# A change to a kernel

A Trainium2 kernel in Tile. Each change is traced through the code before it is run; then its result is given, and at the end why.

## The inputs

From the reference program:

~~~python
D_MODEL = 1024
BATCH = 1
SEQ = 1024
DEPTH = 1
D_PLE = 256
CONV_WIDTH = 4
NORM_EPS = 1e-6
RG_WIDTH = D_MODEL // 2
RG_BLOCKS = 8
RG_BLOCK = RG_WIDTH // RG_BLOCKS
RG_C = 8.0
GDN_HEADS = 8
GDN_DK = 128
GDN_DV = 128
GDN_KEY = GDN_HEADS * GDN_DK
GDN_VAL = GDN_HEADS * GDN_DV
GDN_CHUNK = 64
S5_WIDTH = D_MODEL // 2
S5_GROUP = 16
S5_GROUPS = S5_WIDTH // S5_GROUP
S5_STATE = 64
D_MIX = RG_WIDTH + GDN_VAL + S5_WIDTH
N_IN = 2 * RG_WIDTH + 2 * GDN_KEY + 2 * GDN_VAL + 2 * GDN_HEADS + 2 * S5_WIDTH
kernel_name = 'hymba_style_rglru_gdn_s5_hybrid'
_first_inputs = setup_inputs
_narrow_inputs = setup_inputs
~~~

The reference program's inputs, by name, type and shape:

~~~text
x: float32 [1, 1024, 1024]
p: float32 [1, 1, 1024, 256]
norm_g: float32 [1, 1024]
w_in: float32 [1, 1024, 6160]
rg_conv_w: float32 [1, 4, 512]
rg_conv_b: float32 [1, 512]
rg_w_a: float32 [1, 8, 64, 64]
rg_b_a: float32 [1, 512]
rg_w_x: float32 [1, 8, 64, 64]
rg_b_x: float32 [1, 512]
rg_lambda: float32 [1, 512]
gdn_conv_w: float32 [1, 4, 3072]
gdn_a_log: float32 [1, 8]
gdn_dt_bias: float32 [1, 8]
gdn_norm_g: float32 [1, 128]
s5_a_re: float32 [1, 32, 64]
s5_a_im: float32 [1, 32, 64]
s5_b_re: float32 [1, 32, 64, 16]
s5_b_im: float32 [1, 32, 64, 16]
s5_c_re: float32 [1, 32, 16, 64]
s5_c_im: float32 [1, 32, 16, 64]
s5_d: float32 [1, 512]
s5_log_dt: float32 [1, 32]
s5_w_glu: float32 [1, 512, 512]
s5_b_glu: float32 [1, 512]
w_out: float32 [1, 2048, 1024]
ple_norm_g: float32 [1, 1024]
ple_w_gate: float32 [1, 1024, 1024]
ple_w_proj: float32 [1, 256, 1024]
final_norm_g: float32 [1024]
~~~

## The kernel

This version passes the check below. Parts that the changes do not touch are left out, as marked.

~~~python
import math
from bisect import insort
from contextlib import ExitStack
from inspect import isgenerator
import numpy as np
import concourse.bacc as bacc
import concourse.bass as bass
import concourse.tile as tile
from concourse import bass_utils, mybir
F32 = mybir.dt.float32
F32R = mybir.dt.float32r
AF = mybir.ActivationFunctionType
ALU = mybir.AluOpType
PSUM = bass.MemoryType.PSUM
DMA = "dma"
# ... lines 16 to 18 left out
P = 128
S = 1024
# ... lines 21 to 24 left out
HEADS = 8
# ... lines 26 to 31 left out
SLOTS = dict(raw=2, cy=1, kT=4, dec=2, AT=3, qT=2, AQ=2, vn=2, sz=2, XT=2, kd=1, on=1, sA=1, sW=1)
class Task:
    def __init__(self, gen, lane, room, ready, prio, after):
        self.gen, self.lane, self.room, self.ready, self.prio, self.after, self.done = gen, lane, room, ready, prio, after, False
        self.name = gen.__name__
class Trunk:
# ... lines 38 to 42 left out
    def __init__(self, tc, ins, out):
        self.tc, self.nc, self.i, self.out = tc, tc.nc, ins, out
        self.tasks, self.count, self.last = [], 0, {}
# ... lines 46 to 52 left out
    def now(self):
        return self.free.get(PE, 0.0)
    def pin(self, ins):
        prev = self.last.get(ins.engine)
# ... lines 57 to 59 left out
        self.last[ins.engine] = ins.name
# ... lines 61 to 93 left out
    def shares_port(self, ins, e, outs):
        tens = [z for z in ins.ins if hasattr(z, "bass_ap") and not (len(z.ap) > 1 and all(m == 1 for _, m in z.ap[1:]) and z is not ins.ins[0])]
# ... lines 96 to 99 left out
    def account(self):
        code = self.nc.cur_bb.bb.instructions
        last = 0.0
        for ins in code[self.seen:]:
# ... lines 104 to 112 left out
            ready = 0.0
            for w, t, r in acc:
                m = self.mem.get(t.name)
                if m is None:
                    m = self.mem[t.name] = {}
                    if hasattr(t, "tag"):
                        old = self.tags.setdefault(t.tag, [])
                        b = t.tag_meta.bufs
                        if len(old) >= b:
                            ready = max(ready, sorted(max(self.mem[z].values(), default=0.0) for z in old)[-b])
# ... lines 123 to 128 left out
                for (u, ww, a0, a1, b0, b1), end in m.items():
                    if (w != ww or w and a1 > 1) and a0 < p1 and p0 < a1 and b0 < f1 and f0 < b1:
                        ready = max(ready, end + self.lag(u, unit))
            n = 1
            for _, z in outs[0].ap[1:]:
                n *= z
            port = e in self.port and self.shares_port(ins, e, outs)
            if unit == DMA:
                q0, q1 = self.queue.get(e, (-9.0, 0.0))
                start = max(q1, ready + 1.3, q0 + 0.47)
                end = start + max(0.06, n * outs[0].ap[0][1] * 4 / 359e3)
                self.queue[e] = start, end
            else:
                start = max(self.free.get(e, 0.0), ready)
# ... lines 143 to 147 left out
                if e == PE:
                    if start - self.now > 1.9:
# ... lines 150 to 162 left out
            last = max(last, end + (0.91 if unit == DMA else 0.25))
        self.seen = len(code)
        self.late = max(self.late, last)
        return last
# ... lines 167 to 175 left out
    def ps(self, pool, shape, reads=1):
        t = pool.tile(shape, F32, name=self.names[pool])
        self.open[t.name] = [pool, reads]
        return t
    def room(self, pool, n=1):
        return sum(p is pool for p, _ in self.open.values()) + n <= self.bufs[pool]
    def spawn(self, gen, lane, after=(), room=None, prio=None):
        t = Task(gen, lane, room, self.account(), self.PRIO.get(gen.__name__, 0) if prio is None else prio, tuple(after))
# ... lines 184 to 186 left out
    def step(self, t):
        self.account()
        self.late = 0.0
        for a in t.after:
            t.ready = max(t.ready, a.ready)
        t.after = ()
        try:
            y = next(t.gen)
            if isinstance(y, tuple):
                t.lane, t.room = y
            else:
                t.lane, t.room = y or t.lane, None
        except StopIteration:
            t.done = True
            self.tasks.remove(t)
        self.account()
        t.ready = max(t.ready, self.late)
    def when(self, t):
        if not all(a.done for a in t.after):
            return None
        if t.room is not None and not (t.room() if callable(t.room) else self.room(t.room)):
            return None
        ready = max([t.ready] + [a.ready for a in t.after])
        e = {"v": DVE, "a": ACT, "g": POOL}.get(t.lane)
        return ready if e is None else max(ready, self.free.get(e, 0.0) - self.AHEAD[math.ceil(t.prio) + 1])
    def tick(self):
        self.account()
        side, go = 1, True
        while go:
            go = False
            for t in list(self.tasks):
# ... lines 218 to 220 left out
                if w is not None and w <= self.now:
# ... lines 222 to 225 left out
    def wait(self, cond):
        while not cond():
            self.tick()
            if not cond():
                self.free[PE] = max(self.now, min(z for z in map(self.when, self.tasks) if z is not None))
    def need(self, *tasks):
        self.wait(lambda: all(t.done for t in tasks))
    def slot(self, tag, shape, name, dtype=F32):
        return self.wk.tile(shape, dtype, name=name, tag=tag, bufs=SLOTS[tag])
# ... lines 235 to 252 left out
    def rsqrt(self, pool, x, n, tag, bufs=2):
# ... lines 254 to 262 left out
        for _ in range(3):
# ... lines 264 to 274 left out
    def rstd_of(self, pool, ss, scale, eps, n, tag, bufs=2):
# ... lines 276 to 294 left out
    def norm_x(self, hpool, sp, startup, key):
# ... lines 296 to 314 left out
        sq = [self.slot(tag, [P, 2, 512], "xsq") for tag in ("cy", "kd")]
        tots = []
        def squares(half, sums):
            for k in range(KB):
                yield "a", lambda: there[half, k] <= self.now and all(t.done for t in tots[:-1])
# ... lines 320 to 327 left out
        def scale(half, sums):
            yield "pe", lambda: len(sums) == KB - 1 and all(t.done and t.ready <= self.now for t in sums) and self.room(self.psg)
            ss = self.ps(self.psg, [P, 4])
# ... lines 331 to 340 left out
            yield "pe", self.psg
            rb = self.ps(self.psg, [P, 512], KB)
# ... lines 343 to 356 left out
        for half in range(2):
            sums = []
            self.spawn(squares(half, sums), "a", room=lambda half=half: there[half, 0] <= self.now)
            self.spawn(scale(half, sums), "pe", room=lambda sums=sums: len(sums) == KB - 1)
# ... lines 361 to 374 left out
    def take(self, key):
        self.need(self.wtask[key])
# ... lines 377 to 383 left out
    def psum(self):
        self.need(*self.drains[-2:-1])
        return self.psp.tile([P, 512], F32, name="pp")
    def project(self, blk, evac, room=None, then=None):
        whi, wlo = self.take(blk)
        for half in range(2):
# ... lines 390 to 397 left out
            self.drains.append(self.spawn(self.drain(ps, evac, half), "a", self.drains[-1:], room))
            if then:
                then(half)
    def project_conv(self, blk, wconv, bias, act=None, after=()):
# ... lines 402 to 404 left out
        self.rawbusy.append(lambda: all(t.done for t in out))
        y = self.slot("cy", [P, S], "cy")
        busy, out = self.cybusy, []
        def conv(half):
            sl = slice(512 * half, 512 * half + 512)
            yield "a", lambda: all(t.done for t in busy)
# ... lines 411 to 417 left out
            if act:
                yield "a", lambda: all(t.done for t in after)
# ... lines 420 to 428 left out
    def gates(self, pool, keep):
# ... lines 430 to 444 left out
        bT = self.slot("kT", [32, S], "baT")
        for half in range(2):
            sl = slice(512 * half, 512 * half + 512)
            yield "pe", lambda: not self.hleft[half] and self.room(self.psa)
            ps = self.ps(self.psa, [32, 512])
# ... lines 450 to 457 left out
        ps = self.ps(self.psc, [P, NT, 32])
# ... lines 459 to 510 left out
        ps = self.ps(self.psc, [P, 2, 64], 3)
# ... lines 512 to 534 left out
        self.grow = self.dram.tile([HEADS, S], F32, name="grow")
# ... lines 536 to 553 left out
    def rg_setup(self, cp):
        nc = self.nc
        self.rcw = self.load(cp, "rg_conv_w", [P, 4, 4])
        self.rcb = self.load(cp, "rg_conv_b", [P, 4])
        self.least = cp.tile([P, 1], F32, name="least")
        nc.gpsimd.memset(self.least, 1e-30)
        self.rba = self.load(cp, "rg_b_a", [P, 4])
        self.rbx = self.load(cp, "rg_b_x", [P, 4])
# ... lines 562 to 570 left out
    def rg_tile(self, i, after):
        xr, raw, cv = self.project_conv(i, self.rcw[:, i, :], self.rcb[:, i:i + 1])
        box = []
        t = self.spawn(self.rg_post(i, xr, box), "pe", after=cv + after, room=self.psa)
# ... lines 575 to 580 left out
    def rg_post(self, i, xr, box):
# ... lines 582 to 585 left out
        for w in range(2):
            ps = []
            for half in range(2):
                yield "pe", self.psa
                ps.append(self.ps(self.psa, [P, 512]))
# ... lines 591 to 596 left out
        T = self.slot("sz", [P, S], "rT")
# ... lines 598 to 615 left out
        yield "v", lambda: box and box[0].done
# ... lines 617 to 652 left out
    def s5_base(self, keep, pool):
# ... lines 654 to 662 left out
        T = lambda n: small[:, next(free), :]
# ... lines 664 to 666 left out
        dt, _, _ = yield from self.exp_acc(T, ldt)
# ... lines 668 to 745 left out
        for _ in range(3):
# ... lines 747 to 777 left out
    def s5_tables(self, i, pool, tabs):
# ... lines 779 to 781 left out
        gs = slice(8 * i, 8 * i + 8)
        sh = [P, 8, 16]
        w = pool.tile([P, 7] + sh[1:], F32, name="s_w", bufs=1)
        for z, n in enumerate(("s5_b_re", "s5_b_im", "s5_c_re", "s5_c_im")):
            nc.sync.dma_start(out=w[:, z], in_=self.i[n][:, gs, :])
# ... lines 787 to 790 left out
        G = self.slot("kT", [P, 8, 8, 16], "s_G")
        kr, ki = (a[:, gs].unsqueeze(2).to_broadcast(sh) for a in self.s5k)
        Aq, Bq, Ag, Bg = (a[:, gs, :] for a in self.s5p)
# ... lines 794 to 811 left out
        part = self.spawn(part_g(), "v", room=lambda: i == 0 or i - 1 in self.shifted)
        yield
        yield from q
        QT = self.slot("kT", [P, 8, P], "s_QT")
# ... lines 816 to 850 left out
        for q in range(2):
            pool_ = (self.psc, self.pso)[q]
            yield "pe", lambda: part.done and part.ready <= self.now and self.room(pool_)
# ... lines 854 to 861 left out
        v.tensor_tensor(out=Kp[:, :, 0:16], in0=Kp[:, :, 0:16], in1=self.dd[:, gs, :], op=ALU.add)
        tabs.extend((QT, Kp, Gf, C, Sn, R8[:, gs]))
# ... lines 864 to 874 left out
    def s5_gate(self, i):
# ... lines 876 to 884 left out
        self.rawbusy.append(lambda: sv.done)
    def s5_post(self, i, uP, tabs):
# ... lines 887 to 893 left out
        U = self.slot("kd", sh, "s_U")
# ... lines 895 to 910 left out
        for q in range(2):
            yield "pe", lambda: self.room(self.psg) or self.room(self.psa)
            pt = self.ps(self.psg if self.room(self.psg) else self.psa, [P, 4, P], 2)
# ... lines 914 to 946 left out
        for q in range(2):
            yield "pe", lambda: shifted.done and (self.room(self.psg) or self.room(self.psa))
            pt = self.ps(self.psg if self.room(self.psg) else self.psa, [P, 4, P])
# ... lines 950 to 968 left out
    def gdn_setup(self, cp):
        self.gcw = self.load(cp, "gdn_conv_w", [P, 24, 4])
        self.gng = self.load(cp, "gdn_norm_g", [P, 1])
        nc = self.nc
        self.adiag = self.dram.tile([HEADS, 4, NT, 32, 32], F32, name="adiag")
        self.xdiag = self.dram.tile([HEADS, 4, NT, 32, 32], F32, name="xdiag")
        self.decs = 0
        self.hd = [dict() for _ in range(HEADS)]
    def load_dec(self, h):
        yield "d", lambda: self.decs < SLOTS["dec"]
        self.decs += 1
        dec = self.slot("dec", [P, NT, P], "dec")
        self.nc.sync.dma_start(out=dec, in_=self.dec[h].rearrange("p (t i) -> p t i", t=NT))
        return dec
    def k_proj(self, h):
        nc, d = self.nc, self.hd[h]
        kT = d["kT"] = self.slot("kT", [P, S], "kT")
        def act(y, raw, sl):
            nc.scalar.activation(out=kT[:, sl], in_=y[:, sl], func=AF.Silu)
            yield
        y, raw, cv = self.project_conv(16 + h, self.gcw[:, 8 + h, :], None, act, self.posts[:3] if h < 2 else self.posts)
        d["k"] = self.spawn(self.k_post(h, cv), "d", after=cv[:1] + [self.decays[h]] + ([self.hd[h - 3]["levels"]] if h >= 3 else []))
    def sums(self, src, cv):
        nc = self.nc
        ss = self.tiny.tile([P, NT], F32, name="ss", bufs=2)
        for q in range(2):
            yield "pe", lambda: cv[q].done and cv[q].ready <= self.now and self.room(self.psg)
            pt = self.ps(self.psg, [P, 4, P], 4)
            self.transpose4(src, q, pt)
            yield "a"
            for k in range(4):
                nc.scalar.activation(out=pt[:, k, :], in_=pt[:, k, :], func=AF.Square, accum_out=ss[:, 4 * q + k:4 * q + k + 1])
        yield "v"
        return ss
    def products(self, pt, a, b, q):
        for k in range(4):
            sl = slice((4 * q + k) * P, (4 * q + k + 1) * P)
            self.mm(out=pt[:, k, :], lhsT=a[:, sl], rhs=b[:, sl], start=True, stop=True)
    def k_post(self, h, cv):
        nc, d = self.nc, self.hd[h]
        kT = d["kT"]
        hs = slice(h * NT, (h + 1) * NT)
# ... lines 1011 to 1018 stand in the diff
            self.products(pt, kT, kT, q)
            yield "v"
            for k in range(4):
                t = 4 * q + k
                nc.vector.scalar_tensor_tensor(out=AT[:, t, :], in0=pt[:, k, :], scalar=1.0, in1=self.ident,
                                               op0=ALU.mult, op1=ALU.mult, accum_out=ss[:, t:t + 1])
                if k == 1:
                    yield
        nc.vector.tensor_scalar(out=ss, in0=ss, scalar1=EPS, scalar2=None, op0=ALU.add)
        r = yield from self.rsqrt(self.tiny, ss, NT, "kr")
        bp = d["bp"] = self.tiny.tile([P, NT], F32, name="bp", bufs=5)
        nc.vector.tensor_tensor(out=bp, in0=r, in1=r, op=ALU.mult)
        nc.vector.tensor_tensor(out=bp, in0=bp, in1=self.beta[:, hs], op=ALU.mult)
        sk = d["sk"] = self.tiny.tile([P, NT], F32, name="sk", bufs=5)
        nc.vector.tensor_tensor(out=sk, in0=ss, in1=r, op=ALU.mult)
        for q, pt in enumerate(pts):
            yield "v"
            for k in range(4):
                t = 4 * q + k
                nc.vector.scalar_tensor_tensor(out=AT[:, t, :], in0=pt[:, k, :], scalar=bp[:, t:t + 1],
                                               in1=dec[:, t, :], op0=ALU.mult, op1=ALU.mult)
                if k == 1:
                    yield
        self.decs -= 1
        yield "d"
        for b in range(4):
            bs = slice(32 * b, 32 * b + 32)
            nc.sync.dma_start(out=self.adiag[h, b].rearrange("t j i -> j t i"), in_=AT[bs, :, bs])
    def solve(self, h0):
        nc = self.nc
        A = self.slot("sA", [64, 32, 32], "sA")
        nc.sync.dma_start(out=A, in_=self.adiag[h0:h0 + 2].rearrange("h b t j i -> (h b t) j i"))
        W = self.slot("sW", [64, 32, 32], "sW")
        yield "g"
        nc.gpsimd.memset(W, 0.0)
        nc.gpsimd.affine_select(out=W, in_=W, compare_op=ALU.not_equal, fill=1.0, base=0,
                                pattern=[[1, 32], [-1, 32]], channel_multiplier=0)
        tmp = self.gp.tile([64, 256], F32, name="sT", bufs=1)
        e, lane = (nc.gpsimd, "g") if h0 >= SOLVE_G else (nc.vector, "v")
        yield lane
        for j in range(31):
# ... lines 1060 to 1068 left out
    def q_proj(self, h):
        nc, d = self.nc, self.hd[h]
# ... lines 1071 to 1074 left out
        y, raw, cv = self.project_conv(8 + h, self.gcw[:, h, :], None, act)
        d["q"] = self.spawn(self.q_post(h, cv), "d", after=cv[:1] + [d["k"]])
    def q_post(self, h, cv):
        nc, d = self.nc, self.hd[h]
        dec = yield from self.load_dec(h)
        ps = yield from self.sums(d["qT"], cv)
        cq = d["cq"] = self.tiny.tile([P, NT], F32, name="cq", bufs=3)
        nc.vector.tensor_scalar(out=cq, in0=ps, scalar1=EPS, scalar2=EPS * 128.0, op0=ALU.add, op1=ALU.mult)
        AQ = d["AQ"] = self.slot("AQ", [P, NT, P], "AQ")
        for q in range(2):
            yield "pe", self.psg
            pt = self.ps(self.psg, [P, 4, P])
            self.products(pt, d["kT"], d["qT"], q)
# ... lines 1088 to 1090 left out
    def v_proj(self, h):
        nc, d = self.nc, self.hd[h]
# ... lines 1093 to 1095 left out
        y, raw, cv = self.project_conv(24 + h, self.gcw[:, 16 + h, :], None, act)
        d["v"] = self.spawn(self.v_post(h, y), "pe", after=cv + [d["k"]], room=self.psg)
        self.cybusy = [d["v"]]
    def v_post(self, h, y):
        nc, d = self.nc, self.hd[h]
        vn = d["vn"] = self.slot("vn", [P, NT, P], "vn")
        for q in range(2):
            pt = self.ps(self.psg, [P, 4, P])
# ... lines 1104 to 1108 left out
            if q == 0:
                yield "pe", self.psg
    def z_proj(self, h):
        nc, d = self.nc, self.hd[h]
# ... lines 1113 to 1115 left out
    def levels(self, h):
        nc, gp, d = self.nc, self.gp, self.hd[h]
        a = nc.scalar
        AT = d["AT"]
        XT = d["XT"] = self.slot("XT", [P, NT, P], "XT")
# ... lines 1121 to 1132 left out
        yield "pe", self.psa
        ps = self.ps(self.psa, [P, NT, 32], 2)
# ... lines 1135 to 1142 left out
        yield "pe", self.psa
        ps = self.ps(self.psa, [P, NT, 32], 3)
# ... lines 1145 to 1153 left out
        yield "pe", self.psa
        ps = self.ps(self.psa, [P, NT, 64])
# ... lines 1156 to 1160 left out
        yield "pe", self.psa
        ps = self.ps(self.psa, [P, NT, 64])
# ... lines 1163 to 1166 left out
    def chain(self, h):
        nc, gp, d = self.nc, self.gp, self.hd[h]
        v, a = nc.vector, nc.scalar
        kT, qT, AQ, XT, vn, bp = (d[k] for k in ("kT", "qT", "AQ", "XT", "vn", "bp"))
        on = d["on"] = self.slot("on" if h % 2 else "kd", [P, NT, P], "on")
        so = d["so"] = gp.tile([P, NT], F32, name="so", bufs=2)
        Sm = None
        for t in range(NT):
# ... lines 1175 to 1177 left out
            if t:
                p1 = self.ps(self.psc, [P, P])
                self.mm(out=p1, lhsT=kT[:, sl], rhs=Sm, start=True, stop=True)
# ... lines 1181 to 1183 left out
            if t < NT - 1:
                pk = self.ps(self.psa, [P, P])
                self.tr(out=pk, in_=kT[:, sl], identity=self.ident)
# ... lines 1187 to 1193 left out
            if t < NT - 1:
                kd = gp.tile([P, P], F32, name="kd", bufs=2)
                a.activation(out=kd, in_=pk, func=AF.Copy, scale=self.ekd[:, hc:hc + 1])
# ... lines 1197 to 1203 left out
            if t < NT - 1:
                p3 = self.ps(self.psc, [P, P])
                self.mm(out=p3, lhsT=kd, rhs=V, start=True, stop=True)
# ... lines 1207 to 1216 left out
            yield "pe", lambda: self.room(self.psc) and self.room(self.pso) and self.room(self.psa)
    def chain_out(self, h, t, po, oi):
        nc, gp, d = self.nc, self.gp, self.hd[h]
# ... lines 1220 to 1228 left out
    def finish(self, h):
        nc, gp, d = self.nc, self.gp, self.hd[h]
# ... lines 1231 to 1237 left out
        for q in range(2):
# ... lines 1239 to 1242 left out
            yield "pe", self.psa
            pt = self.ps(self.psa, [P, 4, P])
# ... lines 1245 to 1249 left out
        nc.sync.dma_start(out=self.mix[4 + h], in_=sz)
    def gdn(self, zs):
        hd = self.hd
        for h in range(HEADS):
            d = hd[h]
            prev = [hd[h - 1]["chain"]] if h else []
            d["chain"] = self.spawn(self.chain(h), "pe", [d["levels"], d["q"], d["v"]] + prev,
                                    lambda: self.room(self.psc) and self.room(self.pso) and self.room(self.psa))
            d["fin"] = self.spawn(self.finish(h), "v", [d["chain"], d["z"]])
            if h + 3 < HEADS:
                self.need(*prev)
                self.k_proj(h + 3)
                if h % 2 == 0:
                    hd[h + 2]["solve"] = hd[h + 3]["solve"] = self.spawn(self.solve(h + 2), "d", [hd[h + 2]["k"], hd[h + 3]["k"]])
            if h + 1 < HEADS:
                n = hd[h + 1]
                n["levels"] = self.spawn(self.levels(h + 1), "g", [n["solve"], d["levels"]] + prev)
                self.need(*prev)
                self.q_proj(h + 1)
                self.v_proj(h + 1)
                self.need(*([hd[h - 1]["fin"]] if h else self.decays))
                if h == HEADS - 2:
                    prep = self.spawn(self.glu_prep(zs), "d")
                self.z_proj(h + 1)
        return prep
    def mm3(self, ps, pairs):
        n, last = 0, 3 * len(pairs) - 1
        for (ah, al), (bh, bl) in pairs:
            for l, r in ((ah, bh), (ah, bl), (al, bh)):
                self.fill(out=ps, lhsT=l, rhs=r, start=(n == 0), stop=(n == last))
                n += 1
    def glu_prep(self, zs):
        nc = self.nc
        for k, (ta, tb) in enumerate((("kT", "kT"), ("sA", "sW"), ("vn", "XT"), ("qT", "AQ"))):
            yield "d", lambda: self.decs < SLOTS["dec"] and (self.hd[7]["solve"], self.hd[6]["chain"])[k > 1].done
            self.decs += 1
            z = self.slot("dec", [P, S], "gz")
            nc.sync.dma_start(out=z, in_=self.zd[k])
            yield "a"
            hi, lo = self.slot(ta, [P, S], "gzh", F32R), self.slot(tb, [P, S], "gzl", F32R)
            nc.scalar.copy(out=hi, in_=z)
            yield "v"
# ... lines 1292 to 1298 stand in the diff
            nc.sync.dma_start(out=z, in_=self.zd[i])
            g = self.slot("sz", [P, S], "gg")
            nc.sync.dma_start(out=g, in_=self.sgd[i])
            yield "g"
            nc.gpsimd.tensor_tensor(out=g, in0=g, in1=z, op=ALU.mult)
            box.append(g)
        def glu_post(i, sig, box):
            nc.vector.tensor_tensor(out=sig, in0=sig, in1=box[0].rearrange("p (j c) -> p c j", c=P), op=ALU.mult)
            yield "d"
            nc.sync.dma_start(out=self.mix[12 + i], in_=sig.rearrange("p c j -> p (c j)"))
# ... lines 1309 to 1318 stand in the diff
                sl = slice(512 * half, 512 * half + 512)
                ps = self.psum()
                self.mm3(ps, [((wh[:, k, :], wl[:, k, :]), (zs[k][0][:, sl], zs[k][1][:, sl])) for k in range(4)])
                self.drains.append(self.spawn(self.drain(ps, lambda ps, half, sl, i=i, sig=sig: nc.scalar.activation(
                    out=sig[:, :, 4 * half:4 * half + 4].rearrange("p c j -> p j c"),
                    in_=ps.rearrange("p (j c) -> p j c", c=P), func=AF.Sigmoid, bias=bg[:, i:i + 1]), half), "a", self.drains[-1:]))
            t.append(self.spawn(glu_post(i, sig, box), "v", self.drains[-1:] + [pr]))
        return t
    def ple_proj(self):
        nc = self.nc
        self.ppd = self.dram.tile([S, D], F32, name="ppd")
        H = [slice(0, 512), slice(512, 1024)]
        raws, hl = {}, {}
        tags = iter((("vn", "vn"), ("XT", "XT"), ("sz", "sz"), ("on", "sA")))
        src = ("pT", "ple_w_proj")
        for n in range(2):
            for k in range(2):
                raws[n, k] = self.slot("kT", [P, S], "praw")
                a, b = next(tags)
                hl[n, k] = self.slot(a, [P, S], "ph", F32R), self.slot(b, [P, S], "pl", F32R)
        def part(half, n, k):
            r, (hi, lo) = raws[n, k][:, H[half]], (z[:, H[half]] for z in hl[n, k])
            nc.scalar.copy(out=hi, in_=r)
            e, lane = nc.vector, "v"
            yield lane
            e.tensor_tensor(out=lo, in0=r, in1=hi.bitcast(F32), op=ALU.subtract)
        parts = {}
        for half, n in ((0, 0), (0, 1), (1, 1), (1, 0)):
            for k in range(2):
                nc.sync.dma_start(out=raws[n, k][:, H[half]], in_=self.i[src[n]][k * P:(k + 1) * P, H[half]])
                parts[half, n, k] = self.spawn(part(half, n, k), "a")
            if (half, n) != (0, 0):
                yield
        def save(ps, t, nh, o):
            nc.scalar.copy(out=o[:, t % 2], in_=ps)
            if t % 2:
                yield "g"
                nc.gpsimd.dma_start(out=self.ppd[(t - 1) * P:(t + 1) * P, H[nh]].rearrange("(a p) c -> p a c", p=P), in_=o)
            yield
        yield
        n, banks = 0, (self.psp, self.psa, self.psc, self.psp, self.psa, self.pso)
        for g, nh in ((0, 0), (0, 1), (1, 0), (1, 1)):
            self.need(*(parts[z, m, k] for k in range(2) for z, m in ((g, 0), (nh, 1))))
            for t in range(4 * g, 4 * g + 4):
                tl = slice(t * P, (t + 1) * P)
                if t % 2 == 0:
                    self.need(*self.drains[-3:-2])
                    o = self.slot("AQ", [P, 2, 512], "po")
                pool = banks[n % len(banks)]
                self.need(*self.drains[-len(banks):1 - len(banks)])
                if pool is self.psp:
                    ps = self.psp.tile([P, 512], F32, name="pp")
                else:
                    self.wait(lambda: self.room(pool))
                    ps = self.ps(pool, [P, 512])
                self.mm3(ps, [((hl[0, k][0][:, tl], hl[0, k][1][:, tl]), (hl[1, k][0][:, H[nh]], hl[1, k][1][:, H[nh]]))
                              for k in range(2)])
                self.drains.append(self.spawn(save(ps, t, nh, o), "a", self.drains[-1:]))
                n += 1
    def wstream(self):
        nc = self.nc
        items = [("o", nh, k) for nh in range(2) for k in self.korder] + [("g", n2, k) for n2 in range(2) for k in range(KB)]
        for n, key in enumerate(items):
            yield "d", lambda: self.wused + 16 > n and n < len(self.ws) + 2
            w = self.i["w_out" if key[0] == "o" else "ple_w_gate"]
            raw = self.slot("raw", [P, 512], "wsr")
            nc.sync.dma_start(out=raw, in_=w[key[2] * P:(key[2] + 1) * P, 512 * key[1]:512 * key[1] + 512])
            hl = self.fr.tile([P, 2, 512], F32R, name="ws", bufs=16)
            self.spawn(self.split_late(raw, hl, key, self.ws, nc.gpsimd), "a")
    def split_late(self, raw, hl, key, store, e):
        nc = self.nc
        nc.scalar.copy(out=hl[:, 0, :], in_=raw)
        yield "v" if e is nc.vector else "g"
        e.tensor_tensor(out=hl[:, 1, :], in0=raw, in1=hl[:, 0, :].bitcast(F32), op=ALU.subtract)
        store[key] = hl
    def mstream(self):
        nc = self.nc
        n = 0
        for nh in range(2):
            for g in range(2):
                for k in self.korder:
                    yield "d", lambda: self.mused + 3 > n and n < len(self.ms) + 2 and (k != 4 + HEADS - 1 or self.hd[HEADS - 1]["fin"].done)
                    raw = self.slot("dec", [P, 512], "mr")
                    nc.sync.dma_start(out=raw, in_=self.mix[k, :, 512 * g:512 * g + 512])
                    m = self.slot("AT", [P, 2, 512], "mhl", F32R)
                    self.spawn(self.split_late(raw, m, (nh, g, k), self.ms, nc.vector), "a", prio=self.PRIO["split_soon"])
                    n += 1
    def until(self, store, key):
        self.wait(lambda: key in store)
        return store[key]
    def out_proj(self):
        nc = self.nc
        self.h = [self.slot(t, [P, D], "h") for t in ("qT", "qT", "AQ", "AQ", "vn", "vn", "XT", "XT")]
        sets = [[(self.psp, "pp")] * 2 + [(self.psg, "pg")] * 2,
                [(self.psa, "pg")] * 2 + [(self.psc, "pc"), (self.pso, "po")]]
        def add(tt, sl, ps, nh):
            xt = self.slot("cy", [P, 512], "fx")
            nc.sync.dma_start(out=xt, in_=self.i["x"][tt * P:(tt + 1) * P, sl])
            yield "v"
            nc.vector.tensor_tensor(out=self.h[tt][:, sl], in0=ps, in1=xt, op=ALU.add)
            if nh == 1 and tt == 0:
                self.ple_gains()
            if nh == 1 and tt == 3:
                for z in range(2):
                    self.spawn_norm(z)
                    self.spawn_transpose(z)
        n, adds = 0, []
        for nh in range(2):
            sl = slice(512 * nh, 512 * nh + 512)
            for g in range(2):
                if n >= 2:
                    self.need(*adds[4 * n - 8:4 * n - 4])
                ps = [pool.tile([P, 512], F32, name=nm) for pool, nm in sets[n % 2]]
                n += 1
                for ki, k in enumerate(self.korder):
                    w = self.until(self.ws, ("o", nh, k))
                    m = self.until(self.ms, (nh, g, k))
                    for t in range(4):
                        tl = slice(t * P, (t + 1) * P)
                        for z, (a, b) in enumerate(((0, 0), (0, 1), (1, 0))):
                            self.fill(out=ps[t], lhsT=m[:, a, tl], rhs=w[:, b, :], start=(ki == 0 and z == 0),
                                      stop=(ki == 15 and z == 2))
                    self.mused += 1
                    self.wused += g
                for t in range(4):
                    adds.append(self.spawn(add(4 * g + t, sl, ps[t], nh), "d", adds[-1:]))
    def spawn_norm(self, t):
        self.norms[t] = self.spawn(self.ple_norm(t), "a")
    def spawn_transpose(self, t):
        self.spawn(self.ple_transpose(t), "pe", [self.norms[t]])
    def ple_norm(self, t):
        nc, sp = self.nc, self.tiny
        ht = self.h[t]
        hs = self.hs[t] = self.slot("sz", [P, D], "fhs")
        ss = sp.tile([P, 1], F32, name="fss", bufs=2)
        nc.scalar.activation(out=hs, in_=ht, func=AF.Square, accum_out=ss)
        yield "v"
        r = yield from self.rstd_of(sp, ss, 1.0 / D, EPS, 1, "fr")
        yield
        nc.vector.scalar_tensor_tensor(out=hs, in0=ht, scalar=r, in1=self.plg, op0=ALU.mult, op1=ALU.mult)
    def ple_transpose(self, t):
        ta, tb = ("kT", "kT") if t % 2 else ("sA", "sW")
        th = self.slot(ta, [P, KB, P], "fth", F32R)
        tlo = self.slot(tb, [P, KB, P], "ftl", F32R)
        yield from self.transpose_split(self.hs[t], th, tlo, self.psg)
        self.hT[t] = (th, tlo)
    def stream_setup(self):
        self.ws, self.ms, self.wused, self.mused = {}, {}, 0, 0
        self.norms, self.hT, self.hs = {}, {}, {}
        self.korder = list(range(3 + HEADS)) + [12, 13, 14, 15, 3 + HEADS]
    def ple_gains(self):
        nc = self.nc
        self.plg = self.slot("kT", [P, D], "plg")
        nc.sync.dma_start(out=self.plg, in_=self.i["ple_norm_g"].partition_broadcast(P))
        self.fng = self.slot("kT", [P, D], "fng")
        nc.sync.dma_start(out=self.fng, in_=self.i["final_norm_g"].partition_broadcast(P))
    def ple(self, sp):
        nc = self.nc
        def fetch(t, box):
            pp = self.slot("dec", [P, D], "fpp")
            nc.sync.dma_start(out=pp, in_=self.ppd[t * P:(t + 1) * P, :])
            box.append(pp)
            yield
        def gated(t, gt, box, sl):
            e, lane = (nc.vector, "v") if t == NT - 1 else (nc.gpsimd, "g")
            yield lane
            e.tensor_tensor(out=gt[:, sl], in0=gt[:, sl], in1=box[0][0][:, sl], op=ALU.mult)
            yield
            e.tensor_tensor(out=self.h[t][:, sl], in0=self.h[t][:, sl], in1=gt[:, sl], op=ALU.add)
            yield "a"
            nc.scalar.activation(out=gt[:, sl], in_=self.h[t][:, sl], func=AF.Square,
                                 accum_out=box[1][:, sl.start // 512:sl.start // 512 + 1])
            if t == NT - 1:
                yield "v"
                nc.vector.tensor_tensor(out=box[0][0][:, sl], in0=self.h[t][:, sl], in1=self.fng[:, sl], op=ALU.mult)
        def post(t, ss2, box):
            ht = self.h[t]
            r2 = sp.tile([P, 1], F32, name="fs2", bufs=2)
            nc.vector.tensor_tensor(out=r2, in0=ss2[:, 0:1], in1=ss2[:, 1:2], op=ALU.add)
            r2 = yield from self.rstd_of(sp, r2, 1.0 / D, EPS, 1, "fr2")
            yield
            if t < NT - 1:
                nc.vector.scalar_tensor_tensor(out=ht, in0=ht, scalar=r2[:, 0:1], in1=self.fng, op0=ALU.mult, op1=ALU.mult)
            else:
                nc.vector.tensor_scalar(out=ht[:, :512], in0=box[0][:, :512], scalar1=r2[:, 0:1], scalar2=None, op0=ALU.mult)
                nc.scalar.activation(out=ht[:, 512:], in_=box[0][:, 512:], func=AF.Copy, scale=r2[:, 0:1])
            yield "d"
            for sl in ([slice(0, D)] if t < NT - 1 else [slice(0, 512), slice(512, D)]):
                nc.sync.dma_start(out=self.out[t * P:(t + 1) * P, sl], in_=ht[:, sl])
        posts = []
        for t in range(NT):
            box = []
            f = self.spawn(fetch(t, box), "d", posts[-2:-1])
# ... lines 1512 to 1515 left out
            if t >= 3:
                self.need(posts[t - 3])
            gt = self.slot("AT", [P, D], "fgt")
            ss2, parts = sp.tile([P, 2], F32, name="fss2", bufs=2), []
            for n2 in range(2):
                sl = slice(512 * n2, 512 * n2 + 512)
                wg = [self.until(self.ws, ("g", n2, k)) for k in range(KB)]
# ... lines 1523 to 1530 left out
        self.need(*posts)
    def build(self):
        tc, nc = self.tc, self.nc
        with ExitStack() as st:
            E = st.enter_context
            self.stack = st
            self.dram = E(tc.tile_pool(name="dram", bufs=1, space=DRAM))
            self.mix = self.dram.tile([16, P, S], F32, name="mix")
            cp = E(tc.tile_pool(name="const", bufs=1))
            self.tiny = cp
            self.wk = E(tc.tile_pool(name="wk", bufs=1))
            self.consts(cp)
            self.psp = E(tc.tile_pool(name="psp", bufs=2, space=PSUM))
            self.psg = E(tc.tile_pool(name="psg", bufs=2, space=PSUM))
            self.psa = E(tc.tile_pool(name="psa", bufs=2, space=PSUM))
            self.psc = E(tc.tile_pool(name="psc", bufs=1, space=PSUM))
            self.pso = E(tc.tile_pool(name="pso", bufs=1, space=PSUM))
            hst = ExitStack()
            self.wp = E(tc.tile_pool(name="wp", bufs=2, side="right"))
            hp = hst.enter_context(tc.tile_pool(name="hn", bufs=1, side="right"))
            self.names = {self.psp: "pp", self.psg: "pg", self.psa: "pg", self.psc: "pc", self.pso: "po"}
            self.bufs = {self.psp: 2, self.psg: 2, self.psa: 2, self.psc: 1, self.pso: 1}
            order = [dict(x=0, e=4, s=40, g=44)[z] + i for z, i in ORDER] + [16, 17, 18, 8, 24, 32]
            for h in range(HEADS - 1):
                order += ([19 + h] if h + 3 < HEADS else []) + [9 + h, 25 + h, 33 + h]
# ... lines 1556 to 1561 left out
            self.dec = self.dram.tile([HEADS, P, S], F32, name="dec")
            with ExitStack() as s5s:
                s5k = s5s.enter_context(tc.tile_pool(name="s5k", bufs=1))
                p1 = s5s.enter_context(tc.tile_pool(name="p1s", bufs=1))
                sbs = ExitStack()
                sb = sbs.enter_context(tc.tile_pool(name="s0", bufs=1))
# ... lines 1568 to 1570 left out
                self.norm_x(hp, cp, startup, order[0])
                g = self.spawn(self.gates(sb, cp), "d")
                pass
                tabs, tiles, outs, box, self.shifted = [[] for _ in range(4)], [], [], [], set()
                tables = [self.spawn(self.s5_tables(0, p1, tabs[0]), "d", [base])]
                for _ in startup:
                    pass
                self.rg_setup(cp)
                rg, dec = [g], []
                self.decays = dec
                for kind, i in ORDER:
                    if not box and (i == 1 and kind == OPEN or g.done and base.done):
                        self.need(g, base)
                        sbs.close()
                        box.append(s5s.enter_context(tc.tile_pool(name="s5y", bufs=1)))
                    if kind == "s":
                        self.need(*outs[:-1])
                        if i < 3:
                            tables.append(self.spawn(self.s5_tables(i + 1, p1, tabs[i + 1]), "d", tables[-1:] + tiles[-1:]))
                        tiles.append(self.s5_in(i, [tables[i]] + tiles[-1:], tabs[i], box, outs))
                    elif kind == "g":
                        self.s5_gate(i)
                    elif kind == "x":
                        last = rg[1:]
                        t, gate = self.rg_tile(i, rg)
                        rg = [g, t]
                    else:
                        self.need(*last)
                        self.rg_gate(i, gate)
                self.gdn_setup(cp)
                self.posts = tiles
                for h in range(HEADS):
                    dec.append(self.spawn(self.decay(h), "d", dec[-2:-1] + rg if h < 3 else dec[-2:],
                                          prio=self.PRIO["decay" if h < 3 else "decay_late"]))
                self.k_proj(0)
                self.k_proj(1)
                self.k_proj(2)
                self.need(*tiles, *outs)
            with tc.tile_pool(name="gdn", bufs=1) as self.gp:
                hd = self.hd
                bg = self.load(cp, "s5_b_glu", [P, 4])
                hd[0]["solve"] = hd[1]["solve"] = self.spawn(self.solve(0), "d", [hd[0]["k"], hd[1]["k"]])
                hd[0]["levels"] = self.spawn(self.levels(0), "g", [hd[0]["solve"]])
                self.q_proj(0)
                self.v_proj(0)
                self.z_proj(0)
                zs = []
                prep = self.gdn(zs)
                hst.close()
                self.fr = st.enter_context(tc.tile_pool(name="fr", bufs=1, side="right"))
                self.stream_setup()
# ... lines 1622 to 1630 stand in the diff
    o["x"] = np.asarray(x)[0]
    o["xT"] = o["x"].T
    o["norm_g"] = np.asarray(norm_g)[0].reshape(KB, P).T
    w = np.asarray(w_in)[0]
    big = np.concatenate([w[:, :5120], w[:, 5136:]], axis=1)
    o["w_blk"] = big.reshape(KB, P, 48, P).transpose(2, 1, 0, 3)
    o["w_ba"] = w[:, 5120:5136].reshape(KB, P, 16).transpose(1, 0, 2)
    o["rg_lambda"] = np.asarray(rg_lambda)[0].reshape(4, P).T
    o["gdn_a_log"] = np.asarray(gdn_a_log)[0]
    o["gdn_dt_bias"] = np.asarray(gdn_dt_bias)[0]
    o["rg_conv_w"] = a["rg_conv_w"][0].reshape(4, 4, P).transpose(2, 1, 0)
    for n in ("rg_conv_b", "rg_b_a", "rg_b_x"):
        o[n] = a[n][0].reshape(4, P).T
    for n in ("rg_w_a", "rg_w_x"):
        o[n] = a[n][0].reshape(4, 2, 64, 64)
    o["s5_d"] = a["s5_d"][0].reshape(32, 16).T
    dup = lambda z: np.concatenate([z, z], axis=0)
    o["s5_log_dt"] = a["s5_log_dt"][0]
    for n in ("s5_a_re", "s5_a_im"):
        o[n] = dup(a[n][0].T)
    for n in ("s5_b_re", "s5_b_im"):
        o[n] = dup(a[n][0].transpose(1, 0, 2))
    for n in ("s5_c_re", "s5_c_im"):
        o[n] = dup(a[n][0].transpose(2, 0, 1))
    o["gdn_conv_w"] = a["gdn_conv_w"][0].reshape(4, 24, P).transpose(2, 1, 0)
    o["gdn_norm_g"] = a["gdn_norm_g"][0].reshape(P, 1)
    o["s5_w_glu"] = a["s5_w_glu"][0].reshape(4, P, 4, P).transpose(2, 1, 0, 3)
    o["s5_b_glu"] = a["s5_b_glu"][0].reshape(4, P).T
    o["pT"] = a["p"][0, 0].T
    for n in ("w_out", "ple_norm_g", "ple_w_gate", "ple_w_proj"):
        o[n] = a[n][0]
    o["final_norm_g"] = a["final_norm_g"]
# ... lines 1663 to 1669 stand in the diff
        Trunk(tc, ins, out).build()
    nc.compile()
    return nc
def kernel(**inputs):
    a = layout(**inputs)
    nc = program({k: v.shape for k, v in a.items()})
    r = bass_utils.run_bass_kernel_spmd(nc, [{"in_" + k: v for k, v in a.items()}], core_ids=[0])
    return r.results[0]["out_y"].reshape(1, S, D)
~~~

## The check

Each version is built for the chip and then run in the instruction-level simulator with its race detector on. The run must end, and the outputs must be finite and agree with the reference within bounds. A version can fail by a data race, a semaphore race, a deadlock, NaN or inf, wrong values, a read of memory that it has not written, or a refusal by the build. The simulator fills memory that was never written with NaN and refuses most reads of bytes that still belong to an earlier tile. Tile gives a tile its slot at its first write; tiles of one tag take their slots in the order in which the code first writes them, while other ready work may be reordered; a deadlock over slots is found when the kernel is built.

## Change 1, to the kernel above

~~~diff
--- before.py
+++ after.py
@@ -1011,8 +1011,9 @@
         dec = yield from self.load_dec(h)
         ss = self.tiny.tile([P, NT], F32, name="kss", bufs=2)
         AT = d["AT"] = self.slot("AT", [P, NT, P], "AT")
-        yield "pe", lambda: cv[1].done and cv[1].ready <= self.now and self.room(self.psg, 2)
-        pts = [self.ps(self.psg, [P, 4, P], 8) for _ in range(2)]
+        yield "pe", lambda: cv[1].done and cv[1].ready <= self.now and (self.room(self.psg, 2) or h < 3 and self.room(self.psa, 2))
+        pool = self.psg if self.room(self.psg, 2) else self.psa
+        pts = [self.ps(pool, [P, 4, P], 8) for _ in range(2)]
         for q, pt in enumerate(pts):
             if q:
                 yield "pe"
@@ -1292,7 +1293,7 @@
             nc.vector.tensor_tensor(out=lo, in0=z, in1=hi.bitcast(F32), op=ALU.subtract)
             self.decs -= 1
             zs.append((hi, lo))
-    def glu(self, zs, bg):
+    def glu(self, zs, bg, gs):
         nc = self.nc
         def pre(i, box):
             z = self.slot("cy", [P, S], "gz")
@@ -1309,10 +1310,9 @@
         t, last = [], self.hd[HEADS - 2]["fin"]
         for i in range(4):
             wh, wl = self.take(("g", i))
-            self.need(*t[-2:-1])
-            if i:
+            if i == 3:
                 self.need(last)
-            sig = self.slot("kd" if i % 2 else "kT", [P, P, 8], "gs")
+            sig = self.slot("kd", [P, P, 8], "gs") if i == 3 else gs.tile([P, P, 8], F32, name="gs", bufs=3)
             box = []
             pr = self.spawn(pre(i, box), "d", t[-1:] + [last])
             for half in range(2):
@@ -1622,9 +1622,10 @@
                 self.spawn(self.wstream(), "d", [prep])
                 self.spawn(self.mstream(), "d", [prep])
                 self.need(prep)
-                self.glu(zs, bg)
-                self.out_proj()
-                self.ple(cp)
+                with tc.tile_pool(name="gsig", bufs=1) as gs:
+                    self.glu(zs, bg, gs)
+                    self.out_proj()
+                    self.ple(cp)
 def layout(x, norm_g, w_in, rg_lambda, gdn_a_log, gdn_dt_bias, **kw):
     a = {k: np.asarray(v) for k, v in kw.items()}
     o = {}
@@ -1663,7 +1664,7 @@
     return {k: np.ascontiguousarray(v) for k, v in o.items()}
 _NC = None
 def program(shapes):
-    nc = bacc.Bacc("TRN2", target_bir_lowering=False, num_devices=1, dynamic_dma_scratch_size=8192)
+    nc = bacc.Bacc("TRN2", target_bir_lowering=False, num_devices=1, dynamic_dma_scratch_size=4096)
     ins = {n: nc.dram_tensor("in_" + n, s, F32, kind="ExternalInput").ap() for n, s in shapes.items()}
     out = nc.dram_tensor("out_y", (S, D), F32, kind="ExternalOutput").ap()
     with tile.TileContext(nc) as tc:
~~~

### Trace

1. Hunks, in order.
 - `k_post`: the gate accepts two free slots in `psg` or, for h < 3, two in `psa`; `pool` is picked on resumption, and two [P,4,P] PSUM tiles are taken.
 - `glu` signature: adds `gs`.
 - `glu` loop: drops `self.need(*t[-2:-1])`; `need(last)` moves from i ≥ 1 to i == 3; `sig` moves from tags `kT`/`kd` to a three-slot tile in `gs`, with `kd` only at i = 3.
 - `build`: a `gsig` pool is opened around `glu`, `out_proj` and `ple`.
 - `program`: DMA scratch goes from 8192 to 4096.

2. `k_post`, shape and tag. [P,4,P] fp32 is 512 × 4 = 2048 bytes, one bank. `names` maps `psa` to "pg" and `bufs` gives it 2. `levels`, `chain` and `finish` already use this pool for bank-sized or smaller tiles. PE writes and VectorE reads, and each `scalar_tensor_tensor` has one PSUM tensor input (`pt`), the other being `ident` or `dec`. The operands are legal.

3. Could `pool` be chosen with no room? The gate holds when `psg` has 2 or `psa` has 2. If `psg` is short, the `else` arm takes `psa`. For h ≥ 3 the gate needs `psg`, so the first arm is taken. `step` runs `account()` between gate and resumption, and that call books reads of instructions already emitted; no other generator runs between. Room for the passing arm therefore survives.

4. Is the read count right? Each tile is opened with 8 reads. The first loop reads `pt[:, k, :]` four times and the last loop four more. That makes 8, so the pool is counted free only after the last reader is in the program.

5. Could two `psa` slots held together make a cycle? `rg_post` takes its slots one by one (`yield "pe", self.psa` before each), so it may hold one and wait for another. `k_post` takes both at once, so it never holds one `psa` while asking for the other. After taking them its printed yields are lane yields: "pe", "v", "d" and bare. `dec` came earlier through `load_dec`, and `after=` lists `self.decays[h]`. `levels(0)` waits on `solve`, which waits on `k`, and no `k` waits on `levels` for h < 3. `rsqrt` is called with an SBUF pool and n = 8; most of its body is left out. No printed line lets a holder wait on a `psa` user.

6. `glu` buffers, by trip. i = 0, 1, 2: `gs.tile([P, P, 8], F32, name="gs", bufs=3)`, 4096 bytes a slot, three slots and three tiles, so no reuse. i = 3: `kd`, one slot. Its last printed occupant is `on` of chain 6, since even heads take "kd" and chain 7 takes "on". `need(last)` with `last` = `hd[6]["fin"]` stands directly before that allocation. The old second `kd` user, i = 1, is gone, so no dependence on `t[1]` remains for that slot.

7. Who writes `sig` before `glu_post` reads it? Two drains write columns 0:4 and 4:8 of the last axis. `glu_post` runs after `self.drains[-1:] + [pr]`, and every drain follows its predecessor. Both halves are written. The Sigmoid goes from PSUM to SBUF on ScalarE, as before.

8. Waits removed with `need(*t[-2:-1])`. Slots used by `pre` are `cy` (one) and `sz` (two). `pre(i)` is spawned after `t[-1:] + [last]`, so it starts only after `glu_post(i-1)`, and i = 0 starts after `fin` of head 6. `sz` use stays serial. PSUM is paced by `self.need(*self.drains[-2:-1])` in `psum()`, which does not depend on the posts.

9. The remaining use of those waits: `mix`. `mstream` reads `self.mix[k]`, and its gate names only k = 11. If a read of mix[12..15] were emitted before `glu_post` writes, Tile would see no write to wait for. Formerly posts 0 and 1 were forced before `out_proj`; now no post is forced. Is an early read certain?

10. Order: `korder` is 0..10, 12, 13, 14, 15, 11, so mix[12] is n = 11. The gate `self.mused + 3 > n` needs `mused` ≥ 9, and mix[15] at n = 14 needs `mused` ≥ 12. `mused` rises once per 12 matmuls in `out_proj`. At about 0.22 µs per 512-column matmul (taking one pass) that is about 2.6 µs a trip, so mix[12] is requested about 23 µs and mix[15] about 31 µs into `out_proj`.

11. Posts: a pre/post pair costs two 512 KiB loads (about 5 µs), a GpSimd multiply (about 2.3 µs), a VectorE multiply (about 1.2 µs) and a store (about 3.7 µs), near 12 µs. Store emissions fall at roughly 9, 21, 33 and 46 µs after `fin` 6. If `fin` 6 ends near the end of `glu_prep`, trips 0 to 3 put 20 µs in front of `out_proj`, so reads come at about 43, 46, 48 and 51 µs. All come after their writes, the last by about 5 µs. Where `fin` 6 ends later, the first three trips no longer cover it, and the margin turns negative. That is a real exposure, but `chain(7)` tasks and the `until` waits on the streams also stretch `out_proj`. The decisive timing depends on left-out parts of `account`, so neither outcome follows.

12. Space. `gsig` adds 3 × 4096 = 12288 bytes on the left stack over `gdn`; 4096 come back from the scratch. The left peak may be in the S5 phase, whose pools are closed by then. The gdn-phase total cannot be formed from printed lines, so no overflow is shown. `gsig` closes before `gdn`, keeping stack order.

13. Scratch. The printed GpSimd DMA in `ple_proj` moves 128 × 2 runs of 2 KiB: 256 descriptors over 16 engines, about 17 each with completion. The Trainium skill puts SWDGE rings in an SBUF carveout and warns of hangs when descriptors exceed it. At 16 bytes each, 17 take 272 bytes, well under 4096, though how the builder divides the ring is not printed.

14. Freed `kT` slots: with `sig` gone from `kT`, `plg`, `fng` and the transposed tiles compete with fewer tiles, so no new wait arises there.

15. Weighing: PSUM choice, read counts, tile reuse and `kd` all close. The riskiest new access is the `mstream` read of mix[12..15], closed only by the `mused + 3 > n` pacing and not by an explicit wait; space is the second risk. Neither is shown to fail, so the forecast is a pass with reserve.

Verdict before the run: it passes the check (chance of passing: 70 in 100).

### Result

The version produced NaN or inf.

~~~text
NonfiniteError: mix_57 has 65536 nan elements, 100%
~~~

## Trying a fix

Step 9 of the trace named this fault and steps 10 and 11 left it to pacing. The 65536 elements, 100%, of `mix_57` are one whole [128, 512] read in `mstream`, so likely from mix[12..15], emitted before `glu_post` stored there.

~~~diff
--- before.py
+++ after.py
@@ -1398,5 +1398,5 @@
             for g in range(2):
                 for k in self.korder:
-                    yield "d", lambda: self.mused + 3 > n and n < len(self.ms) + 2 and (k != 4 + HEADS - 1 or self.hd[HEADS - 1]["fin"].done)
+                    yield "d", lambda: self.mused + 3 > n and n < len(self.ms) + 2 and (k != 4 + HEADS - 1 or self.hd[HEADS - 1]["fin"].done) and (k < 12 or self.glu_posts[k - 12].done)
                     raw = self.slot("dec", [P, 512], "mr")
                     nc.sync.dma_start(out=raw, in_=self.mix[k, :, 512 * g:512 * g + 512])
@@ -1624,5 +1624,5 @@
                 self.need(prep)
                 with tc.tile_pool(name="gsig", bufs=1) as gs:
-                    self.glu(zs, bg, gs)
+                    self.glu_posts = self.glu(zs, bg, gs)
                     self.out_proj()
                     self.ple(cp)
~~~

Each read of mix[12..15] now follows its store in program order, so Tile sees the write. The list exists by then: `mused` must reach 9 first, in `out_proj`. No post waits on `mstream`, and `adds`, which share `cy`, are spawned only after all four blocks are read, so no cycle shows. Slots and space do not change. What remains is a later fault that the NaN hid, or a left-out line of the scheduler. Chance of passing: 88 in 100.

The patched version passed the check.

The run confirms that holding each load of mix[12..15] until its `glu_post` is done removes the NaN; the patched version was not run on a chip. It cures the fault without order beyond the data's need, and gives up only the early request of a block not yet stored. It does not show which of the four blocks was read early. Loads of mix[4..10] still rest on `need` calls elsewhere; a `fin` gate in `mstream` would tie them directly.

## Why change 1 failed

Dependencies are traced in emission order, so a DRAM load emitted before the store of its bytes gets no wait on that store. Before the change `need(*t[-2:-1])` forced posts 0 and 1 ahead of `out_proj`, and `need(last)` stood before trip 1; posts 2 and 3 had only pacing. On a chip, too, the early load would fetch whatever HBM held, which need not be the block; this was not run.

The trace in hindsight. Steps 9 and 10 reached the right place with right counts: `mused` ≥ 9 for mix[12], ≥ 12 for mix[15]. Step 11 gave too much weight to one case. It leaned on the case that "`fin` 6 ends near the end of `glu_prep`", giving all four trips, 20 µs, as cover; it named the opposite case as a real exposure, and rightly said that the left-out lines decide the timing, but an undecided order is no ground for a pass.

No printed line secures that case. `gdn` needs only head 5's `fin` at h = 6; `glu_prep` waits for `self.hd[6]["chain"]`, not `fin`; and the diff moves `need(last)` to i == 3, letting trips 0 to 2 run before `fin` 6. With one trip of cover, about 5 µs, the step's own figures put loads at about 28, 31, 33 and 36 µs against stores at 9, 21, 33 and 46: the last is lost by about 10 µs. These are estimates, not run.

Step 15 then counted pacing as what "closed" the access, although no wait tied the load to the store. The patched version supplies that wait with `self.glu_posts[k - 12].done`.

To carry over. When a change removes or delays `need` calls, list the DRAM loads emitted by other tasks whose stores those calls forced first or gave more time to be emitted; pacing by a matmul counter does not make a load wait for a store not yet emitted.
